# A change to a kernel

A Trainium2 kernel in raw Bass. Each change is traced through the code before it is run; then its result is given, and at the end why.

## The inputs

From the reference program:

~~~python
D_MODEL = 2048
BATCH = 1
SEQ = 256
DEPTH = 1
CHUNK = 64
D_MIX = D_MODEL
NORM_EPS = 1e-6
DSA_WIDTH = D_MIX // 2
DSA_HEAD_DIM = 128
DSA_HEADS = DSA_WIDTH // DSA_HEAD_DIM
IDX_HEADS = 16
IDX_DIM = 64
TOPK_MAX = 256
ROPE_THETA = 10000.0
RWKV_WIDTH = D_MIX - DSA_WIDTH
RWKV_HEAD_DIM = 64
RWKV_HEADS = RWKV_WIDTH // RWKV_HEAD_DIM
DECAY_LORA = 64
AICL_LORA = 64
GATE_LORA = 160
GN_EPS = 64e-5
N_GROUPS = 4
EXPERTS_PER_GROUP = 4
N_EXPERTS = N_GROUPS * EXPERTS_PER_GROUP
TOP_K_IN_GROUP = 2
D_EXPERT = 512
DSA_SPLITS = (DSA_WIDTH, DSA_WIDTH, DSA_WIDTH, IDX_HEADS * IDX_DIM, IDX_DIM, IDX_HEADS)
RWKV_SPLITS = (RWKV_WIDTH, DECAY_LORA, RWKV_WIDTH, RWKV_WIDTH, AICL_LORA, GATE_LORA)
DSA_COLS = sum(DSA_SPLITS)
RWKV_COLS = sum(RWKV_SPLITS)
IN_COLS = DSA_COLS + RWKV_COLS
A_HEADS = 8
A_EXPAND = 128
A_HEAD_V = 128
A_WIDTH = A_HEADS * A_EXPAND
A_CHUNK = 16
B_GROUPS = ((128, 1), (512, 4), (2048, 16))
B_HEADS_PER_GROUP = 4
B_HEAD_DIM = 64
C_WIDTH = 768
def setup_inputs(seed=0):
    out = dict(first_inputs(seed))
    for name, value in second_inputs(seed + 1).items():
        if name != "x":
            out[name + "_2"] = value
    return out
def setup_inputs(seed=0):
    import zlib
    import numpy as np
    out = dict(_drawn_inputs(seed))
    spreads = {}
    factors = {'q_gain': 7.277,
     'k_gain': 8.0,
     'k_k': 22.336,
     'k_a': 3.0,
     'ln_x_w': 6.824,
     'ln_x_b': 26.91,
     'b_route_group': 8.0,
     'b_route_expert': 29.315,
     'rel_bias_2': 49.662,
     'mix_norm_pre_2': 5.194,
     'mix_norm_post_2': 86.251,
     'b_gate_2': 37.926,
     'hgrn_norm_w_2': 53.989,
     'conv_b_2': 64.0,
     'conv_ln_g_2': 200.0,
     'conv_ln_b_2': 200.0,
     'mlp_norm_pre_2': 21.656,
     'mlp_norm_post_2': 88.651,
     'g_ffn': 4.797}
    for name, (base, spread) in spreads.items():
        noise = np.random.default_rng([zlib.crc32(name.encode()), seed]).standard_normal(out[name].shape)
        drawn = base * np.exp(spread * noise) if base else spread * noise
        out[name] = __import__('jax').numpy.asarray(drawn.astype(out[name].dtype))
    for name, factor in factors.items():
        out[name] = (out[name] * factor).astype(out[name].dtype)
    return out
~~~

## The kernel

This version passes the check below. Parts that the changes do not touch are left out, as marked.

~~~python
from contextlib import ExitStack
import numpy as np
import concourse.bass as bass
from concourse import mybir
F32 = mybir.dt.float32
F32R = mybir.dt.float32r
U32 = mybir.dt.uint32
ALU = mybir.AluOpType
ACT = mybir.ActivationFunctionType
AX = mybir.AxisListType
P = 128
D = 2048
S = 256
T = S // P
KT = D // P
RING = 8
FEW = 4
KC = 4
NB = 512
HD, NH = 128, 8
IH, ID = 16, 64
AW = NH * HD
RH, RN = 16, 64
TOPK = 64
QCH = 64
# ... lines 26 to 29 left out
W1 = IN1 // 24
NG, EPG = 4, 4
NE = NG * EPG
FE = 512
SLICES = 16
GH, GK = 8, 128
GW = GH * GK
BH, BD = 12, 64
# ... lines 38 to 40 left out
CT = CW // P
# ... lines 42 to 65 left out
        block = u // (2 * h) == w // (2 * h)
# ... lines 67 to 111 left out
        self.engine, self.sem, self.n = engine, sem, 0
# ... lines 113 to 122 left out
        self.loads, self.uses = [0] * RING, [0] * RING
    def packed(self, cols, slots):
        flat = self.buf[:].rearrange("p s k n -> p (s k n)")
        return flat[:, 0:slots * KC * cols].rearrange("p (s k n) -> p s k n", s=slots, n=cols)
    def load(self, sp, slot, src, k, cols=NB, view=None):
        sp.wait_ge(self.free[slot], k)
        dst = (self.buf if view is None else view)[:, slot, :, 0:cols]
        sp.dma_start(dst, src).then_inc(self.full[slot], 16)
    def first(self, sp, src, slots=RING, begin=0, view=None):
        for j in range(begin, slots):
            ap = src(0, j)
            self.load(sp, j, ap, self.loads[j] + 1, ap.shape[-1], view)
            self.loads[j] += 1
    def rest(self, sp, src, iters, body, slots=RING):
        per, base = body // slots, [n - 1 for n in self.loads]
        if iters > 1:
            with sp.Fori(0, iters - 1) as i:
                for j in range(slots, body + slots):
                    ap = src(i, j) if j < body else src(i + 1, j - body)
                    self.load(sp, j % slots, ap, i * per + (base[j % slots] + j // slots + 1), ap.shape[-1])
        for j in range(slots, body):
            ap = src(iters - 1, j)
            self.load(sp, j % slots, ap, base[j % slots] + (iters - 1) * per + j // slots + 1, ap.shape[-1])
        for n in range(slots):
            self.loads[n] = base[n] + iters * per
    def done(self, engine, j, i, body, slots=RING):
        engine.wait_ge(self.free[j % slots], i * (body // slots) + (self.uses[j % slots] + j // slots + 2))
    def used(self, iters, body, slots=RING):
        for n in range(slots):
            self.uses[n] += iters * body // slots
class Split:
    HALF = KC // 2
    def __init__(self, stage, ring, act, body, ready=None, slots=RING, width=NB, view=None):
        self.view = ring.buf if view is None else view
        self.ring, self.act, self.body, self.nc = ring, act, body, stage.chip.nc
        self.ready, self.slots = ready is not None, slots
        self.w = [stage.sb(f"w_{n}", [P, 4, self.HALF, width], F32R) for n in ("hi", "lo")]
        self.a = ready if self.ready else [stage.sb(f"a_{n}", [P, KT, S], F32R) for n in ("hi", "lo")]
# ... lines 161 to 165 left out
    def begin_scalar(self, sc, cols=lambda j: NB):
        for q in range(4):
            ks = slice(q * KC, (q + 1) * KC)
            self.nc.scalar.copy(self.a[0][:, ks], self.act[:, ks]).then_inc(self.act_hi, 1)
            if q < 2:
                self.hi(sc, q, 0, cols(q))
    def begin_vector(self, ve, cols=lambda j: NB):
        for q in range(4):
            ks = slice(q * KC, (q + 1) * KC)
            ve.wait_ge(self.act_hi, q + 1)
            self.nc.vector.tensor_tensor(self.a[1][:, ks], self.act[:, ks], self.a[0][:, ks].bitcast(F32),
                                         ALU.subtract).then_inc(self.act_lo, 1)
            if q < 2:
                self.lo(ve, q, 0, cols(q))
    def begin_tensor(self, pe):
        pe.sem_inc(self.half_used, 2)
# ... lines 182 to 189 left out
    def chunks(self, make, engine, i, first, last, cols=lambda j: NB):
        for j in range(first, last):
            make(engine, j, i, cols(j))
# ... lines 193 to 196 left out
    def done(self, engine, j, i=0):
        self.ring.done(engine, j, i, self.body, self.slots)
    def half_done(self, engine, j):
        engine.wait_ge(self.half_used, j + 3)
    def hi_half(self, sc, j, half, i, cols=NB):
        ring, slot = self.ring, j % self.slots
# ... lines 203 to 210 left out
    def hi(self, sc, j, i, cols=NB):
        for half in range(2):
            self.hi_half(sc, j, half, i, cols)
    def lo_half(self, ve, j, half, i, cols=NB):
# ... lines 215 to 218 left out
    def lo(self, ve, j, i, cols=NB):
        for half in range(2):
            self.lo_half(ve, j, half, i, cols)
    def use_half(self, pe, j, half, out, parts, k0, first, last, cols=NB, tiles=T, i=0):
# ... lines 223 to 233 left out
    def use(self, pe, j, i, out, parts, k0, first, last, cols=NB, tiles=T):
        if not self.ready:
            pe.wait_ge(self.act_lo, k0 // KC + 1)
        for half in range(2):
            self.use_half(pe, j, half, out, parts, k0, first and half == 0, last and half == 1, cols, tiles, i)
# ... lines 239 to 252 left out
def root(nc, x, y, asked, rooted):
    nc.scalar.wait_ge(asked, 1)
    nc.scalar.activation(y, x, ACT.Sqrt).then_inc(rooted, 1)
class Chip:
    def __init__(self, nc, ctx, dram):
        self.nc, self.dram = nc, dram
        self.psum = ctx.enter_context(nc.psum_tensor("psum", [P, 8, 512], F32))
        self.const = ctx.enter_context(nc.sbuf_tensor("const", [P, MAIN], F32))
        self.ring = Ring(nc, lambda n: ctx.enter_context(nc.semaphore(n)),
                         ctx.enter_context(nc.sbuf_tensor("ring", [P, RING, KC, NB], F32)))
        self.cols = ctx.enter_context(nc.sbuf_tensor("cols", [P, P], F32))
        self.warm = ctx.enter_context(nc.sbuf_tensor("warm", [P, 1], F32))
    def c(self, name):
        at, n = COL[name]
        return self.const[:, at:at + n]
    def warm_root(self):
        self.nc.scalar.activation(self.warm[:], self.c("ones")[:, 0:1], ACT.Sqrt)
class Stage:
    def __init__(self, chip, name):
        self.chip, self.name, self.ctx, self.sems = chip, name, ExitStack(), []
# ... lines 273 to 280 left out
    def sb(self, name, shape, dt=F32):
        return self.ctx.enter_context(self.chip.nc.sbuf_tensor(f"{self.name}_{name}", shape, dt))
    def sem(self, name):
        self.sems.append(self.chip.nc.alloc_semaphore(f"{self.name}_{name}"))
        return self.sems[-1]
    def steps(self, engine, name):
        return Steps(engine, self.sem(name))
CC = {}
# ... lines 289 to 294 left out
def load_parameters(chip, x, y, sums, zero, first_weights):
    nc, ring, d = chip.nc, chip.ring, chip.dram
    with Stage(chip, "par") as st:
        rows = st.sb("rows", [P, P])
        loaded, rows_in, turned, cleared = (st.sem(n) for n in ("loaded", "rows_in", "turned", "cleared"))
        x_in = [st.sem(f"x_in{t}") for t in range(T)]
        with nc.Block() as block:
            @block.sync
            def _(sp):
                src = d["x"][0].rearrange("(t p) n -> t p n", p=P)
                for t in range(T):
                    sp.dma_start(x[:, t], src[t]).then_inc(x_in[t], 16)
                ring.first(sp, first_weights, 3, 0, ring.packed(W1, FEW))
            @block.tensor
            def _(pe):
                for slot in range(RING):
                    pe.sem_inc(ring.free[slot], 1)
                pe.wait_ge(loaded, 16)
                pe.wait_ge(rows_in, 16 * len(CC))
                nc.tensor.transpose(chip.psum[:, 0, 0:NPAR], rows[0:NPAR, :],
                                    chip.c("ident")[0:NPAR, 0:NPAR]).then_inc(turned, 1)
            @block.vector
            def _(ve):
                nc.vector.memset(zero, 0.0).then_inc(cleared, 1)
                ve.wait_ge(turned, 1)
                nc.vector.tensor_copy(chip.cols[:, 0:NPAR], chip.psum[:, 0, 0:NPAR]).then_inc(cleared, 1)
            @block.scalar
            def _(sc):
                sc.dma_start(chip.const[:], d["consts"][:, 0:MAIN]).then_inc(loaded, 16)
# ... lines 324 to 328 left out
                sc.wait_ge(loaded, 16)
                chip.warm_root()
                for t in range(T):
                    sc.wait_ge(x_in[t], 16)
                    nc.scalar.activation(y[:, t], x[:, t], ACT.Square, accum_out=sums[:, t])
class Normed:
    def __init__(self, chip, st, x, y, sums, out, gain, shift=None):
        self.chip, self.x, self.y, self.sums, self.out, self.gain, self.shift = chip, x, y, sums, out, gain, shift
        self.mean, self.rs, self.tmp = (st.sb(f"n_{n}", [P, T]) for n in ("mean", "rs", "tmp"))
        self.dve, self.asked, self.rooted, self.scaled, self.turned, self.left, self.left2 = (
            st.sem(f"n_{n}") for n in ("dve", "asked", "rooted", "scaled", "turned", "left", "left2"))
        self.groups = KT // 2
    def bank(self, g):
        return self.chip.psum[:, 2 + g % 6]
    def root(self):
        root(self.chip.nc, self.mean[:], self.rs[:], self.asked, self.rooted)
# ... lines 345 to 354 left out
    def tensor(self, pe):
        nc = self.chip.nc
        for g in range(self.groups):
            pe.wait_ge(self.scaled, T * (g // 2 + 1))
            if g >= 6:
                pe.wait_ge((self.left, self.left2)[g % 2], (g - 6) // 2 + 1)
            turn(nc, pe, self.bank(g), self.chip.c("ident"),
                 [self.y[:, t, k * P:(k + 1) * P] for k in (2 * g, 2 * g + 1) for t in range(T)], self.turned)
# ... lines 363 to 395 left out
class Modulation:
    def __init__(self, chip, ctx):
        nc = chip.nc
        self.chip, self.used, self.loaded, self.left, self.start = chip, 0, 0, 0, 0
        self.row = ctx.enter_context(nc.sbuf_tensor("ada_row", [P, NB], F32))
        self.copied, self.stored = (ctx.enter_context(nc.semaphore(f"ada_{n}")) for n in ("copied", "stored"))
# ... lines 402 to 417 stand in the diff
        for j in range(self.SPARE):
# ... lines 419 to 446 stand in the diff
        self.loaded += RING
    def end(self, upto):
        ring, n = self.chip.ring, (upto - self.start) // RING
        ring.loads, ring.uses = [x + n - 1 for x in self.loads], [x + n for x in self.uses]
    def load(self, sp, upto):
        for j in range(self.loaded, upto):
            self.chip.ring.load(sp, j % RING, self.source(0, 0), self.loads[j % RING] + (j - self.start) // RING)
            self.loaded += 1
    def use(self, pe, n):
        ring, nc = self.chip.ring, self.chip.nc
        for j in range(self.used, self.used + n):
            part, k = divmod(j, KT)
            if k == 0 and part:
                pe.wait_ge(self.copied, part)
            pe.wait_ge(ring.full[j % RING], 16 * (self.uses[j % RING] + (j - self.start) // RING + 1))
# ... lines 462 to 464 left out
            mm.then_inc(ring.free[j % RING], 1)
        self.used += n
    def leave(self, sc):
        last = self.left * KT + KT - 1
        sc.wait_ge(self.chip.ring.free[last % RING], self.uses[last % RING] + (last - self.start) // RING + 2)
        self.row_out(sc)
    def row_out(self, sc):
        part, nc = self.left, self.chip.nc
        if part:
            sc.wait_ge(self.stored, 16 * part)
        nc.scalar.copy(self.row[:], self.bank(part)).then_inc(self.copied, 1)
        sc.wait_ge(self.copied, part + 1)
        to = self.chip.dram["mod"][0, part * D:(part + 1) * D].rearrange("(b n) -> b n", n=NB)
        sc.dma_start(to, self.row[0:P:32]).then_inc(self.stored, 16)
        self.left += 1
def row(ap):
    return ap.partition_broadcast(P).rearrange("p a n -> p (a n)")
def rwkv(chip, mixT, ada, next_weights):
    nc, d, bank = chip.nc, chip.dram, chip.psum
# ... lines 484 to 493 left out
    with Stage(chip, "rw") as st:
# ... lines 495 to 499 left out
        bonus, norm, stat, newton = (st.sb(n, [P, T, RH]) for n in ("bonus", "norm", "stat", "newton"))
        lam = st.sb("lam", [P, Q, 2 * T])
        mask = lambda n: masks[:, COL[n][0] - RW0:COL[n][0] - RW0 + H]
        part = lambda i, n=1: pool_[:, 2048 * i:2048 * (i + n)]
# ... lines 504 to 518 left out
        flat = lambda a: a.rearrange("p t n -> p (t n)")
# ... lines 520 to 528 left out
        (small_in, ups_in, gup_in, k_in, rows_in, r_in, rk_in, masks_in, v_in, dve, pool_dve, ones_in, mixed, small,
         turned, made, sig, asked, rooted, cum, gate_left, lam_made, exps, act, ready) = (st.sem(n) for n in (
# ... lines 531 to 540 left out
        with nc.Block() as block:
            @block.sync
            def _(sp):
# ... lines 544 to 558 left out
                sp.dma_start(cur[:, :, R0:R0 + AW], at(1, 0, AW)).then_inc(r_in, 16)
                sp.dma_start(prev[:, :, R0:R0 + AW], at(0, 0, AW)).then_inc(r_in, 16)
# ... lines 561 to 566 stand in the diff
                step = Steps(po, pool_dve)
                nc.gpsimd.memset(low[LW:LW + 1, 0:2], 1.0).then_inc(ones_in, 1)
# ... lines 569 to 579 left out
            def _(ve):
# ... lines 581 to 596 left out
                ve.sem_inc(asked, 1)
                ve.wait_ge(r_in, 48)
                shift(R0, AW)
                ve.wait_ge(rooted, 1)
# ... lines 601 to 678 left out
            def _(sc):
# ... lines 680 to 685 left out
                for j, dst in enumerate((sig_w, rate)):
                    for t in range(T):
# ... lines 688 to 698 stand in the diff
                c4 = bank[:, 0:4].rearrange("p (t b) n -> p t b n", t=T)
                two = lambda a: a.rearrange("p t (b n) -> p t b n", b=2)
                nc.scalar.activation(tmp, tmp, ACT.Exp).then_inc(act, 1)
                for dst, sign in ((fall, -1.0), (grow[:], 1.0)):
# ... lines 703 to 713 stand in the diff
                sc.dma_start(mu_v[:], mu_of(2 * AW + LW, AW)).then_inc(v_in, 16)
# ... lines 715 to 724 left out
                for c in range(2 * T):
# ... lines 726 to 728 left out
                    nc.scalar.copy(y[sp_, t].rearrange("p (q h c) -> p h q c", h=2, c=RN),
# ... lines 730 to 736 stand in the diff
                        mm = nc.tensor.transpose(bank[0:n, j, t * P:(t + 1) * P], cur[:, t, at_:at_ + n], chip.c("ident"))
# ... lines 738 to 758 left out
                for t in range(T):
# ... lines 760 to 764 left out
                    for b in range(2):
                        n = slice(b * 512, (b + 1) * 512)
# ... lines 767 to 773 stand in the diff
                                              sig_w[:, t, q * P:(q + 1) * P], chip.c("decay_all"), start=True, stop=True)
                mm.then_inc(lam_made, 1)
                ada.use(pe, 8)
                pe.wait_ge(lam_made, 2)
                pe.wait_ge(gate_left, 2)
                for f in range(16):
                    a, i = divmod(f, 4)
                    x = (kk[:], rate[:], r, k)[a]
# ... lines 782 to 787 stand in the diff
                    for j in range(4):
                        q, t = 2 * i + j // 2, j % 2
# ... lines 790 to 800 stand in the diff
                        for cp in range(2):
# ... lines 802 to 930 left out
        rows_in, dve, asked, rooted, ready, turned, left = (
            st.sem(n) for n in ("rows_in4", "dve4", "asked4", "rooted4", "ready4", "turned4", "left4"))
        with nc.Block() as block:
            @block.sync
# ... lines 935 to 942 stand in the diff
                step = Steps(ve, dve)
                step(nc.vector.tensor_reduce(stat[:], heads(y), AX.X, ALU.add))
                step(nc.vector.tensor_scalar(stat[:], stat[:], 1.0 / RN, None, ALU.mult))
                step(nc.vector.tensor_tensor(heads(y), heads(y), over(stat[:], 3, RN), ALU.subtract))
                step(nc.vector.tensor_tensor(sq[:], y, y, ALU.mult))
                step(nc.vector.tensor_reduce(stat[:], heads(sq[:]), AX.X, ALU.add))
# ... lines 949 to 951 left out
                step(nc.vector.tensor_tensor(heads(y), heads(y), over(norm[:], 3, RN), ALU.mult))
# ... lines 953 to 956 left out
                step(nc.vector.tensor_tensor(sq[:], y, gate[:], ALU.mult))
# ... lines 958 to 964 stand in the diff
                        kt, t = 2 * g + q // T, q % T
                        mm = nc.tensor.transpose(bank[:, g, q * P:(q + 1) * P], sq[:, t, kt * P:(kt + 1) * P], chip.c("ident"))
                    mm.then_inc(turned, 1)
# ... lines 968 to 1020 stand in the diff
    def __init__(self, chip, st):
        self.d = chip.dram
        self.w, self.b = st.sb("w", [P, KT, NG + NE]), st.sb("b", [P, NG + NE])
        self.masks = st.sb("masks", [P, NCONST - RT0])
        self.w_in, self.b_in, self.masks_in = (st.sem(n) for n in ("w_in", "b_in", "masks_in"))
    def load(self, sp):
        w, b, d = self.w, self.b, self.d
        sp.dma_start(w[:, :, 0:NG], d["w_route_group"][0].rearrange("(k p) n -> p k n", p=P)).then_inc(self.w_in, 16)
        sp.dma_start(w[:, :, NG:], d["w_route_expert"][0].rearrange("(k p) n -> p k n", p=P)).then_inc(self.w_in, 16)
        sp.dma_start(b[:, 0:NG], row(d["b_route_group"])).then_inc(self.b_in, 16)
        sp.dma_start(b[:, NG:], row(d["b_route_expert"])).then_inc(self.b_in, 16)
        sp.dma_start(self.masks[:], d["consts"][:, RT0:NCONST]).then_inc(self.masks_in, 16)
def normed_parts(chip, name, x, y, parts, gain, ada, inputs):
    nc, bank = chip.nc, chip.psum
    with Stage(chip, name) as st:
        mean, scale, tmp = st.sb("mean", [P, T]), st.sb("scale", [P, T]), st.sb("tmp", [P, T])
        summed, dve, asked, rooted, scaled, turned, hi_made, lo_made = (
            st.sem(n) for n in ("summed", "dve", "asked", "rooted", "scaled", "turned", "hi_made", "lo_made"))
        groups = KT // 2
        src = lambda k: bank[:, k // 2 % 4, k % 2 * S:(k % 2 + 1) * S]
        with nc.Block() as block:
            @block.sync
            def _(sp):
                inputs.load(sp)
                ada.load(sp, 96)
            @block.scalar
            def _(sc):
                for t in range(T):
                    nc.scalar.activation(y[:, t], x[:, t], ACT.Square, accum_out=mean[:, t:t + 1]).then_inc(summed, 1)
                root(nc, mean[:], scale[:], asked, rooted)
                for g in range(groups):
                    sc.wait_ge(turned, g + 1)
                    for k in (2 * g, 2 * g + 1):
                        ins = nc.scalar.activation(parts[0][:, k], src(k), ACT.Identity, scale=gain[:, k:k + 1])
                    ins.then_inc(hi_made, 1)
# ... lines 1056 to 1070 left out
            def _(pe):
                ada.use(pe, 8)
                pe.wait_ge(scaled, T)
                for g in range(groups):
                    if g >= 4:
                        pe.wait_ge(lo_made, g - 3)
                    for q in range(2 * T):
                        k, t = 2 * g + q // T, q % T
                        mm = nc.tensor.transpose(bank[:, g % 4, q * P:(q + 1) * P], y[:, t, k * P:(k + 1) * P],
                                                 chip.c("ident"))
                    mm.then_inc(turned, 1)
class Routing:
    def __init__(self, ctx, nc):
        sb = lambda n, s, dt=F32: ctx.enter_context(nc.sbuf_tensor(f"rt_{n}", s, dt))
        self.parts = [sb(f"a_{n}", [P, KT, S], F32R) for n in ("hi", "lo")]
        self.slot_parts = [sb(f"s_{n}", [P, KT, SLOTS], F32R) for n in ("hi", "lo")]
# ... lines 1087 to 1102 left out
def route(chip, y, rt, back, gain, ada, inputs, source):
    nc, d, bank = chip.nc, chip.dram, chip.psum
    N = NG + NE
    with Stage(chip, "route") as st:
        w, b, masks, w_in, b_in, masks_in = inputs.w, inputs.b, inputs.masks, inputs.w_in, inputs.b_in, inputs.masks_in
        w_parts = [st.sb(f"w_{n}", [P, KT, N], F32R) for n in ("hi", "lo")]
# ... lines 1109 to 1119 left out
        (w_hi, w_lo, made, copied, turned, dve, gone, exps, picked, counted, slotted, weighed,
         backs, gathered, hi_made, lo_made) = (
            st.sem(n) for n in ("w_hi", "w_lo", "made", "copied", "turned", "dve", "shifted",
# ... lines 1123 to 1127 left out
        spare = (5, 6, 7, 0)
        gather = lambda k: bank[:, spare[k % 4], 0:SLOTS]
        with nc.Block() as block:
            @block.sync
            def _(sp):
                sp.wait_ge(ordered, 1)
                chip.ring.first(sp, expert_chunk(sp, rt, source))
            @block.tensor
            def _(pe):
# ... lines 1137 to 1142 left out
                pe.wait_ge(copied, 1)
# ... lines 1144 to 1157 left out
                pe.wait_ge(ada.copied, 6)
# ... lines 1159 to 1278 left out
    nc, ring, bank, d = chip.nc, chip.ring, chip.psum, chip.dram
    n_up, one = 8, 12
    last = len(ROUNDS) - 1
    body = len(ROUNDS) * one
    base = lambda s: n_up + s * one
    rank = lambda s: ROUNDS[s][0]
    tiles = lambda s: T if rank(s) == 0 else 1
# ... lines 1286 to 1289 left out
        split = Split(st, ring, None, body, ready=rt.parts)
        heT = [st.sb(f"heT_{n}", [P, KC, S], F32R) for n in ("hi", "lo")]
# ... lines 1292 to 1303 left out
        flat = lambda k: bank[:, 4 + k].rearrange("p (k s) -> p k s", k=2)
# ... lines 1305 to 1307 left out
            def _(sp):
                chunk = expert_chunk(sp, rt, source)
                sp.wait_ge(ada.stored, 16 * 6)
                sp.dma_start(mod_rows, d["mod"][0:1].rearrange("a (r p) -> (a r) p", p=P)).then_inc(mod_in, 16)
                sp.dma_start(mod_bias, d["b_ada_2"].rearrange("a (r p) -> (a r) p", p=P)).then_inc(mod_in, 16)
                ring.rest(sp, chunk, 1, body)
                ring.first(sp, next_weights, FEW)
# ... lines 1315 to 1472 left out
    nc, ring, bank, d = chip.nc, chip.ring, chip.psum, chip.dram
    flat = act[:].rearrange("p (t k) s -> p t (k s)", t=T)
# ... lines 1475 to 1478 left out
    body, last = one * per, SLICES - 1
    rounds, left = divmod(last, per)
    pair = lambda b: 4 if b % 2 == 0 else 6
    base = lambda e: n_up + e * one
    at = lambda i, e, step, first: i * (per * step) + (e * step + first)
    with Stage(chip, "mlp") as st:
        split = Split(st, ring, act, body)
        n_sums = st.sb("n_sums", [P, T, 2])
        norm = Normed(chip, st, x, out, n_sums[:], act, gain, shift)
# ... lines 1488 to 1492 left out
        heT = [st.sb(f"heT_{n}", [P, KC, S], F32R) for n in ("hi", "lo")]
# ... lines 1494 to 1497 left out
        rows_in, dve, squared, asked, rooted, summed, stored = (
            st.sem(n) for n in ("rows_in", "dve", "squared", "asked", "rooted", "summed", "stored"))
# ... lines 1500 to 1673 left out
        mm = nc.tensor.transpose(bank[:, q * P:(q + 1) * P], x, ident)
# ... lines 1675 to 1677 left out
class Ticks:
    def __init__(self, *parts):
        self.now, self.parts = 0, [[part, next(part)] for part in parts]
    def __call__(self):
        for item in self.parts:
            while item[1] is not None and item[1] <= self.now:
                item[1] = next(item[0], None)
        self.now += 1
    def rest(self):
        while any(due is not None for _, due in self.parts):
            self()
# ... lines 1689 to 1701 left out
        self.chip = chip
# ... lines 1703 to 1717 left out
    def tensor(self, pe):
        yield 4
        pe.wait_ge(self.wide, 1)
        for h in range(BH):
            yield 4 + h
            if h >= 4:
                pe.wait_ge(self.vecs, h - 3)
            self.chip.nc.tensor.matmul(self.chip.psum[:, 4 + h % 4, 0:BVEC], self.tabw[:, h], self.hot[:, h // BGH],
                                       start=True, stop=True).then_inc(self.made, 1)
# ... lines 1727 to 1742 left out
        self.chip, self.start, self.stored = chip, start, stored
# ... lines 1744 to 1755 left out
        self.end = start + self.TAPS + 2 * CK
# ... lines 1757 to 1767 left out
        chip, nc, bank = self.chip, self.chip.nc, self.chip.psum
# ... lines 1769 to 1788 left out
        nc, bank = self.chip.nc, self.chip.psum
# ... lines 1790 to 1804 left out
        nc, bank, acc, step = self.chip.nc, self.chip.psum, self.acc, Steps(ve, self.dve)
# ... lines 1806 to 1812 left out
        n, done = step.n, CT // 2
# ... lines 1814 to 1850 left out
        self.chip, self.yT, self.start, self.stored = chip, yT, start, stored
# ... lines 1852 to 1865 left out
        self.stat, self.rs, self.nt = (tiled(rooms.flat(small + n * T * GH, T * GH), GH) for n in range(3))
# ... lines 1867 to 1874 left out
        self.after = start + self.FIRST + self.EACH * self.LEVELS
# ... lines 1876 to 1885 left out
        part = lambda j: d["proj2"][:, j * GW:(j + 1) * GW].rearrange("(t p) n -> p t n", p=P)
# ... lines 1887 to 1898 left out
        nc, bank = self.chip.nc, self.chip.psum
        for g, (src, _) in enumerate(self.turns):
# ... lines 1901 to 1941 left out
        nc, bank, step = self.chip.nc, self.chip.psum, Steps(sc, self.act)
# ... lines 1943 to 1950 left out
        for g, (_, dst) in enumerate(self.turns):
# ... lines 1952 to 1993 left out
        nc, bank, step = self.chip.nc, self.chip.psum, Steps(ve, self.dve)
# ... lines 1995 to 2088 left out
        self.chip, self.yT, self.start, self.stored = chip, yT, start, stored
# ... lines 2090 to 2109 left out
        part = lambda j: d["proj2"][:, 4 * GW + j * BW:4 * GW + (j + 1) * BW].rearrange("(t p) n -> p t n", p=P)
# ... lines 2111 to 2121 left out
        chip, nc, bank, n3 = self.chip, self.chip.nc, self.chip.psum, len(GROUPS)
# ... lines 2123 to 2125 left out
        for g, (src, _) in enumerate(self.turns):
# ... lines 2127 to 2171 left out
        nc, bank, n3 = self.chip.nc, self.chip.psum, len(GROUPS)
# ... lines 2173 to 2242 left out
def second_mixers(chip, x1, yT, gain, shift, sums, squares, weights, next_weights):
# ... lines 2244 to 2250 left out
    with Stage(chip, "mx") as st:
# ... lines 2252 to 2257 left out
        rooms.work = early.enter_context(nc.sbuf_tensor("mx_work", [P, n_work], F32))
# ... lines 2259 to 2446 left out
                def leave(b):
                    split.done(ve, (WO0 + b) * KC + KC - 1)
                    at = slice(b * NB, (b + 1) * NB)
                    for t in range(T):
                        nc.vector.tensor_tensor(mg.merged[:, t, at], bank[:, of_span(b % 3).start + t], mg.row[:, at],
                                                ALU.mult).then_inc(mg.left, 1)
# ... lines 2453 to 2506 left out
class SparseAttention:
    A, B, C, E = 46, 68, 104, 156
# ... lines 2509 to 2649 left out
    def scalar(self, sc):
# ... lines 2651 to 2653 left out
        def leave(g):
            sc.wait_ge(self.turned, g + 1 if g < IH // 4 else g + 2)
            nc.scalar.copy(self.turn_of(g)[1], wide(4 + g % 3)).then_inc(self.left, 1)
# ... lines 2657 to 2694 left out
        for m in range(len(self.pairs) + 2):
# ... lines 2696 to 2711 left out
            if 1 <= m <= len(self.pairs):
# ... lines 2713 to 2717 left out
                dst = self.probT[:, (m - 1) % 2].rearrange("p (j k) n -> p j k n", j=2)[:, :, 0:t + 1]
                nc.scalar.copy(dst, src).then_inc(self.pt_left, 1)
# ... lines 2720 to 2735 left out
    def vector(self, ve):
# ... lines 2737 to 2740 left out
        tick = self.A
# ... lines 2742 to 2768 left out
        def admit(t):
            for c in range(2):
                lo, adm = c * QCH, (2 * t + c + 1) * QCH
# ... lines 2772 to 2793 left out
        tick = self.C + 12
# ... lines 2795 to 2813 left out
        for m in range(len(self.pairs) + 1):
# ... lines 2815 to 2822 left out
            if m < len(self.pairs):
# ... lines 2824 to 2829 left out
                step(nc.vector.scalar_tensor_tensor(x, src, HD ** -0.5, over(self.barred[:, t, 0:keys(t)], 1, 2),
# ... lines 2831 to 2837 stand in the diff
    rows = dst[first_row:first_row + S].rearrange("(t p) (b n) -> b p t n", p=P, n=W1)
    pair = lambda n: slice(n % 2 * T, n % 2 * T + T)
    tiles = lambda a: a.rearrange("p (t n) -> p t n", t=T)
    flat = ring.buf[:].rearrange("p s k n -> p (s k n)")
    with Stage(chip, "in1") as st:
        split = Split(st, ring, actT, body, slots=FEW, width=W1, view=ring.packed(W1, FEW))
        norm = Normed(chip, st, tiles(pool[:, 0:T * D]), tiles(pool[:, T * D:]), sums, actT, gain)
        out = st.sb("out", [P, 2, T, W1])
        evicted, zeroed, conditioned = (st.sem(n) for n in ("evicted", "zeroed", "conditioned"))
        stored = [st.sem(f"stored{n}") for n in range(2)]
        def in_dram(engine, n):
            for q in range(2):
# ... lines 2850 to 2856 stand in the diff
                tick = Ticks(da.sync(sp), ada.spare_sync(sp))
                sp.dma_start(d["proj1"][0:1, DSA_COLS:IN1], qkT[0:1, 0:RW_COLS]).then_inc(zeroed, 16)
                ring.first(sp, weights, FEW, 3, split.view)
                for j in range(body):
                    tick()
                    m = j + FEW
                    if m < body:
                        ring.load(sp, m % FEW, weights(0, m), ring.loads[m % FEW] + m // FEW, W1, split.view)
                    tick()
                tick.rest()
                for n in range(FEW):
                    ring.loads[n] += body // FEW - 1
# ... lines 2869 to 2880 stand in the diff
                    n, c = divmod(j, KC)
# ... lines 2882 to 2891 left out
            def _(sc):
                tick = Ticks(da.scalar(sc), ada.spare_scalar(sc))
# ... lines 2894 to 2901 left out
                nc.scalar.activation(chip.cols[:, at:at + n], chip.cols[:, at:at + n], ACT.Silu).then_inc(conditioned, 1)
                for j in range(body):
                    n, c = divmod(j, KC)
                    for half in range(2):
# ... lines 2906 to 2909 left out
                        if c == KC - 1 and half == 1:
# ... lines 2911 to 2913 left out
                            nc.scalar.copy(out[:, n % 2], bank[:, pair(n), 0:W1]).then_inc(evicted, 1)
# ... lines 2915 to 2918 left out
            def _(ve):
                tick = Ticks(da.vector(ve))
                norm.factors(ve)
                for q in range(KC):
                    norm.scale(q)
                norm.parts_lo(ve, split, lambda: split.lo(ve, 0, 0, W1), lambda: split.lo(ve, 1, 0, W1))
                for j in range(body):
                    for half in range(2):
                        if j + 2 < body:
                            split.lo_half(ve, j + 2, half, 0, W1)
# ... lines 2929 to 2935 stand in the diff
    up = d["w_e_up"][0].rearrange("e (c k p) n -> e c p k n", p=P, k=KC)
# ... lines 2937 to 2968 left out
def program(nc, d):
    src = load_order(d)
    with ExitStack() as ctx:
        chip = Chip(nc, ctx, d)
        gain = lambda n: chip.cols[:, CC[n][0]:CC[n][0] + KT]
        actT = ctx.enter_context(nc.sbuf_tensor("actT", [P, KT, S], F32))
        ada = Modulation(chip, ctx)
        with Stage(chip, "pro") as st:
# ... lines 2977 to 2987 stand in the diff
        with ExitStack() as moe:
            rt = Routing(moe, nc)
            y = actT[:].rearrange("p (t k) s -> p t (k s)", t=T)
            with Stage(chip, "rin") as rin:
                inputs = RouteInputs(chip, rin)
                normed_parts(chip, "norm_ffn", x1, y, rt.parts, gain("g_ffn"), ada, inputs)
                he, sums = y[:, 0, 0:T * FE].rearrange("p (t n) -> p t n", t=T), y[:, 1]
# ... lines 2995 to 3012 left out
def declare(nc, arrays):
# ... lines 3014 to 3016 left out
    d["proj1"] = nc.dram_tensor("proj1", (S + 1, IN1), F32, kind="Internal").ap()
# ... lines 3018 to 3037 left out
~~~

## The check

Each version is built for the chip and then run in the instruction-level simulator with its race detector on. The run must end, and the outputs must be finite and agree with the reference within bounds. A version can fail by a data race, a semaphore race, a deadlock, NaN or inf, wrong values, a read of memory that it has not written, or a refusal by the build. The simulator fills memory that was never written with NaN and refuses most reads of bytes that still belong to an earlier tile.

## Change 1, to the kernel above

~~~diff
--- before.py
+++ after.py
@@ -402,16 +402,15 @@
         at = CC["c_2"][0]
         self.c = lambda k: chip.cols[:, at + k:at + k + 1].broadcast_to([P, 32])
         self.bank = lambda part: chip.psum[:, 7]
-    def source_next(self, i, j):
-        return self.source(i, self.SPARE + j)
     def source(self, i, j):
         part, k = divmod(self.loaded + j, KT)
         w = self.chip.dram["w_ada_2"][0]
         return w[k * P:(k + 1) * P, part * D:(part + 1) * D].rearrange("p (b n) -> p b n", n=NB)
     SPARE = 48
-    def spares(self, st, tiles, conditioned):
-        self.tiles, self.conditioned = tiles, conditioned
+    def spares(self, st, tiles):
+        self.tiles = tiles
         self.filled, self.spent = [st.sem(f"filled{n}") for n in range(2)], st.sem("spent")
+        self.base = self.used
     def spare_tick(self, j):
         return 9 + 15 * j // 4
     def spare_sync(self, sp):
@@ -419,28 +418,31 @@
             yield max(0, self.spare_tick(j - 2) + 1)
             if j >= 2:
                 sp.wait_ge(self.spent, j - 1)
-            sp.dma_start(self.tiles[j % 2], self.source(0, j)).then_inc(self.filled[j % 2], 16)
-    def spare_tensor(self, pe):
-        nc = self.chip.nc
+            self.spare_load(sp, j)
+    def spare_load(self, sp, j):
+        sp.dma_start(self.tiles[j % 2], self.source(0, j)).then_inc(self.filled[j % 2], 16)
+    def spare_use(self, pe, j):
+        nc, (part, k) = self.chip.nc, divmod(self.base + j, KT)
+        if k == 0 and part:
+            pe.wait_ge(self.copied, part)
+        pe.wait_ge(self.filled[j % 2], 16 * (j // 2 + 1))
+        for b in range(4):
+            mm = nc.tensor.matmul(self.bank(part)[32 * b:32 * b + 32], self.c(k), self.tiles[j % 2][:, b],
+                                  start=(k == 0), stop=(k == KT - 1))
+        mm.then_inc(self.spent, 1)
+    def spare_tensor(self, pe, conditioned):
         for j in range(self.SPARE):
-            part, k = divmod(j, KT)
             yield self.spare_tick(j)
             if j == 0:
-                pe.wait_ge(self.conditioned, 1)
-            if k == 0 and part:
-                pe.wait_ge(self.copied, part)
-            pe.wait_ge(self.filled[j % 2], 16 * (j // 2 + 1))
-            for b in range(4):
-                mm = nc.tensor.matmul(self.bank(part)[32 * b:32 * b + 32], self.c(k), self.tiles[j % 2][:, b],
-                                      start=(k == 0), stop=(k == KT - 1))
-            mm.then_inc(self.spent, 1)
+                pe.wait_ge(conditioned, 1)
+            self.spare_use(pe, j)
     def spare_scalar(self, sc):
         for part in range(self.SPARE // KT):
             yield self.spare_tick(part * KT + KT - 1) + 1
             sc.wait_ge(self.spent, part * KT + KT)
             self.row_out(sc)
-    def spared(self):
-        self.used = self.loaded = self.SPARE
+    def spared(self, n):
+        self.used = self.loaded = self.base + n
     def begin(self):
         ring = self.chip.ring
         self.loads, self.uses, self.start = list(ring.loads), list(ring.uses), self.loaded
@@ -561,6 +563,8 @@
                 sp.dma_start(mu[:, R0:R0 + AW], mu_of(0, AW)).then_inc(r_in, 16)
                 sp.dma_start(rows[:, 2], row(d["r_k"].rearrange("a h c -> a (h c)"))).then_inc(rk_in, 16)
                 sp.dma_start(masks[:], d["consts"][:, RW0:HG0]).then_inc(masks_in, 16)
+                chip.ring.first(sp, ada.source)
+                ada.begin()
                 ada.load(sp, 72)
             @block.gpsimd
             def _(po):
@@ -688,11 +692,11 @@
                         sc.wait_ge(made, 2 * j + t + 1)
                         nc.scalar.activation(dst[:, t].rearrange("p (b n) -> p b n", b=2),
                                              bank[:, 4:6] if j else bank[:, 2 * t:2 * t + 2], ACT.Sigmoid).then_inc(sig, 1)
+                root(nc, stat[:], norm[:], asked, rooted)
                 for t in range(T):
                     sc.wait_ge(made, 5 + t)
                     nc.scalar.copy(gate[:, t].rearrange("p (b n) -> p b n", b=2),
                                    bank[:, 4:6]).then_inc(gate_left, 1)
-                root(nc, stat[:], norm[:], asked, rooted)
                 sc.wait_ge(lam_made, 1)
                 nc.scalar.activation(lam[:].rearrange("p h c -> p (h c)"), bank[:, 6, 0:Q * 2 * T], ACT.Exp).then_inc(lam_made, 1)
                 sc.wait_ge(exps, 1)
@@ -703,11 +707,11 @@
                     for t in range(T):
                         ins = nc.scalar.activation(two(dst)[:, t], c4[:, t], ACT.Exp, scale=sign)
                     ins.then_inc(act, 1)
-                ada.leave(sc)
                 for f in range(12):
                     sc.wait_ge(xT_turned, f + 1)
                     nc.scalar.copy((aT, bT, rT)[f // 4][:, f % 4 * 2:f % 4 * 2 + 2],
                                    bank[:, 4 + f % 3].rearrange("p (k s) -> p k s", k=2)).then_inc(xT_act, 1)
+                ada.leave(sc)
                 sc.wait_ge(prod, 10)
                 sc.dma_start(tall(v), at(1, 2 * AW + LW, AW)).then_inc(v_in, 16)
                 sc.dma_start(tall(v_prev), at(0, 2 * AW + LW, AW)).then_inc(v_in, 16)
@@ -730,7 +734,6 @@
                                    bank[sp_, b:b + 2].rearrange("p h (q c) -> p h q c", c=RN)).then_inc(yo_left, 1)
             @block.tensor
             def _(pe):
-                ada.use(pe, 4)
                 pe.wait_ge(small, 2)
                 for j, (at_, n) in enumerate(((W0, LW), (A0, LA), (G0, P), (G0 + P, LG - P))):
                     for t in range(T):
@@ -767,7 +770,6 @@
                         nc.tensor.matmul(bank[:, 4 + b], low[:, 2, tt], gup[:, n], start=True, stop=False)
                         mm = nc.tensor.matmul(bank[:, 4 + b], low[0:LG - P, 3, tt], gup2[:, n], start=False, stop=True)
                     mm.then_inc(made, 1)
-                    ada.use(pe, 2)
                 for t in range(T):
                     for q in range(Q):
                         mm = nc.tensor.matmul(bank[:, 6, q * 2 * T + 2 * t:q * 2 * T + 2 * t + 2],
@@ -782,6 +784,7 @@
                     if i == 0:
                         pe.wait_ge(ready, a + 1)
                     if f == 15:
+                        ada.use(pe, 4)
                         pe.wait_ge(xT_dve, 1)
                     elif f >= 3:
                         pe.wait_ge(xT_act, f - 2)
@@ -790,11 +793,13 @@
                         mm = nc.tensor.transpose(bank[:, 4 + f % 3, j * P:(j + 1) * P], x[:, t, q * P:(q + 1) * P],
                                                  chip.c("ident"))
                     mm.then_inc(xT_turned, 1)
+                ada.use(pe, 4)
                 pe.wait_ge(xT_act, 12)
                 pe.wait_ge(xT_dve, 4)
-                pe.wait_ge(ada.copied, 4)
                 for f in range(8):
                     t, qh, kind = f // 4, f // 2 % 2, f % 2
+                    if f == 3:
+                        pe.wait_ge(ada.copied, 4)
                     if f >= 4:
                         pe.wait_ge(masked, f - 3)
                     for q in range(4 * qh, 4 * qh + 4):
@@ -935,8 +940,7 @@
             def _(sp):
                 sp.dma_start(lnr[:, 0], row(d["ln_x_w"])).then_inc(rows_in, 16)
                 sp.dma_start(lnr[:, 1], row(d["ln_x_b"])).then_inc(rows_in, 16)
-                ada.load(sp, 80)
-                ada.end(80)
+                ada.end(72)
                 chip.ring.first(sp, next_weights)
             @block.vector
             def _(ve):
@@ -958,7 +962,7 @@
                 ve.sem_inc(ready, 1)
             @block.tensor
             def _(pe):
-                ada.use(pe, 16)
+                ada.use(pe, 8)
                 pe.wait_ge(ready, 1)
                 for g in range(4):
                     for q in range(4):
@@ -968,53 +972,63 @@
             @block.scalar
             def _(sc):
                 root(nc, stat[:], norm[:], asked, rooted)
-                ada.leave(sc)
                 for g in range(4):
                     sc.wait_ge(turned, g + 1)
                     nc.scalar.copy(mixT[:, NH + 2 * g:NH + 2 * g + 2], bank[:, g].rearrange("p (k s) -> p k s", k=2)).then_inc(left, 1)
-def square_product(chip, st, act, weights, next_weights, load, begin, leave):
-    ring, bank = chip.ring, chip.psum
+def mix_output(chip, mixT, x1, ada, weights, next_weights):
+    nc, d, ring, bank = chip.nc, chip.dram, chip.ring, chip.psum
     body = KT // KC * (D // NB)
-    left = st.sem("left")
-    split = Split(st, ring, act, body)
     pair = lambda b: slice((b % 2) * T, (b % 2) * T + T)
-    with chip.nc.Block() as block:
-        @block.sync
-        def _(sp):
-            load(sp)
-            ring.rest(sp, weights, 1, body)
-            if next_weights is not None:
+    spare, begin = KT // 2, 3
+    with Stage(chip, "wout") as st:
+        x_in, left = st.sem("x_in"), st.sem("left")
+        split = Split(st, ring, mixT, body)
+        ada.spares(st, [st.sb(f"spare{n}", [P, 4, NB])[:] for n in range(2)])
+        with nc.Block() as block:
+            @block.sync
+            def _(sp):
+                sp.dma_start(x1[:], d["x"][0].rearrange("(t p) n -> p t n", p=P)).then_inc(x_in, 16)
+                for j in range(2):
+                    ada.spare_load(sp, j)
+                for j in range(RING, body):
+                    ring.load(sp, j % RING, weights(0, j), ring.loads[j % RING] + j // RING)
+                    if 2 <= j - begin - RING + 2 < spare:
+                        sp.wait_ge(ada.spent, j - begin - RING + 1)
+                        ada.spare_load(sp, j - begin - RING + 2)
+                for n in range(RING):
+                    ring.loads[n] += body // RING - 1
+                for j in range(body - begin - RING + 2, spare):
+                    sp.wait_ge(ada.spent, j - 1)
+                    ada.spare_load(sp, j)
+                ada.spared(spare)
                 ring.first(sp, next_weights)
-        @block.tensor
-        def _(pe):
-            split.begin_tensor(pe)
-            for j in range(body):
-                b, c = divmod(j, KC)
-                if c == 0 and b >= 2:
-                    pe.wait_ge(left, b - 1)
-                split.use(pe, j, 0, lambda t, b=b: bank[:, pair(b).start + t], split.parts,
-                          c * KC, c == 0, c == KC - 1)
-        @block.scalar
-        def _(sc):
-            split.begin_scalar(sc)
-            split.chunks(split.hi, sc, 0, 2, body)
-        @block.vector
-        def _(ve):
-            split.begin_vector(ve)
-            begin(ve)
-            for b in range(D // NB):
-                split.chunks(split.lo, ve, 0, b * KC + 2, min(b * KC + KC + 2, body))
-                ring.done(ve, b * KC + KC - 1, 0, body)
-                leave(slice(b * NB, (b + 1) * NB), bank[:, pair(b)]).then_inc(left, 1)
-    ring.used(1, body)
-def mix_output(chip, mixT, x1, weights, next_weights):
-    nc, d = chip.nc, chip.dram
-    with Stage(chip, "wout") as st:
-        x_in = st.sem("x_in")
-        def load_x(sp):
-            sp.dma_start(x1[:], d["x"][0].rearrange("(t p) n -> p t n", p=P)).then_inc(x_in, 16)
-        square_product(chip, st, mixT, weights, next_weights, load_x, lambda ve: ve.wait_ge(x_in, 16),
-                       lambda n, pair: nc.vector.tensor_tensor(x1[:, :, n], x1[:, :, n], pair, ALU.add))
+            @block.tensor
+            def _(pe):
+                split.begin_tensor(pe)
+                for j in range(body):
+                    b, c = divmod(j, KC)
+                    if c == 0 and b >= 2:
+                        pe.wait_ge(left, b - 1)
+                    split.use(pe, j, 0, lambda t, b=b: bank[:, pair(b).start + t], split.parts,
+                              c * KC, c == 0, c == KC - 1)
+                    if begin <= j < begin + spare:
+                        ada.spare_use(pe, j - begin)
+            @block.scalar
+            def _(sc):
+                split.begin_scalar(sc)
+                split.chunks(split.hi, sc, 0, 2, body)
+                sc.wait_ge(ada.spent, spare)
+                ada.row_out(sc)
+            @block.vector
+            def _(ve):
+                split.begin_vector(ve)
+                ve.wait_ge(x_in, 16)
+                for b in range(D // NB):
+                    split.chunks(split.lo, ve, 0, b * KC + 2, min(b * KC + KC + 2, body))
+                    ring.done(ve, b * KC + KC - 1, 0, body)
+                    n = slice(b * NB, (b + 1) * NB)
+                    nc.vector.tensor_tensor(x1[:, :, n], x1[:, :, n], bank[:, pair(b)], ALU.add).then_inc(left, 1)
+        ring.used(1, body)
 CAP, AT = (0, P, 86, 64), (0, 0, P, P + 86)
 SLOTS = AT[3] + CAP[3]
 class RouteInputs:
@@ -2831,7 +2845,7 @@
                                                     ALU.mult, ALU.add))
                 nc.vector.tensor_reduce(self.most[:, m % 4], x, AX.X, ALU.max, negate=True).then_inc(self.masked, 1)
 BLOCKS1 = [9, 10, 11, 12, 13] + list(range(9)) + list(range(14, 24))
-def first_stream(chip, pool, sums, qkT, actT, gain, weights, dst, first_row, ada, next_weights):
+def first_stream(chip, pool, sums, qkT, actT, gain, weights, dst, first_row, ada):
     nc, ring, d, bank = chip.nc, chip.ring, chip.dram, chip.psum
     blocks = len(BLOCKS1)
     body = blocks * KC
@@ -2850,7 +2864,7 @@
                 engine.wait_ge(stored[q], 16 * ((n + 1 - q) // 2))
         da = SparseAttention(chip, st, pool, flat[:, FEW * KC * NB:], qkT, actT, in_dram)
         ada.spares(st, (st.sb("spare", [P, 4, NB])[:],
-                        flat[:, FEW * KC * W1:FEW * KC * W1 + 4 * NB].rearrange("p (b n) -> p b n", n=NB)), conditioned)
+                        flat[:, FEW * KC * W1:FEW * KC * W1 + 4 * NB].rearrange("p (b n) -> p b n", n=NB)))
         with nc.Block() as block:
             @block.sync
             def _(sp):
@@ -2869,12 +2883,11 @@
                     split.done(sp, body - FEW + n)
                 sp.wait_ge(ada.spent, ada.SPARE)
                 sp.wait_ge(da.ov_left, len(da.pairs))
-                ring.first(sp, next_weights)
                 sp.wait_ge(zeroed, 16)
                 in_dram(sp, blocks)
             @block.tensor
             def _(pe):
-                tick = Ticks(da.tensor(pe), ada.spare_tensor(pe))
+                tick = Ticks(da.tensor(pe), ada.spare_tensor(pe, conditioned))
                 split.begin_tensor(pe)
                 norm.tensor(pe)
                 for j in range(body):
@@ -2929,7 +2942,7 @@
                         tick()
                 tick.rest()
         ring.used(1, body, FEW)
-        ada.spared()
+        ada.spared(ada.SPARE)
 def load_order(d):
     win, wout = weight_blocks(d["w_in"][0], W1), weight_blocks(d["w_out"][0], NB)
     gate = d["w_e_gate"][0].rearrange("e (c k p) n -> e c p k n", p=P, k=KC)
@@ -2977,11 +2990,10 @@
             pool, qkT, sums0 = st.sb("pool", [P, 2 * T * D]), st.sb("qkT", [P, 2 * NH * S]), st.sb("sums", [P, T, 1])
             tiles = lambda n: pool[:, n * T * D:(n + 1) * T * D].rearrange("p (t n) -> p t n", t=T)
             load_parameters(chip, tiles(0), tiles(1), sums0, qkT[0:1, 0:RW_COLS], src["win"])
-            first_stream(chip, pool, sums0[:], qkT, actT, gain("g_mix"), src["win"], d["proj1"], 1, ada, ada.source_next)
-        ada.begin()
+            first_stream(chip, pool, sums0[:], qkT, actT, gain("g_mix"), src["win"], d["proj1"], 1, ada)
         rwkv(chip, actT, ada, src["wout"])
         x1 = ctx.enter_context(nc.sbuf_tensor("x1", [P, T, D], F32))
-        mix_output(chip, actT, x1, src["wout"], ada.source)
+        mix_output(chip, actT, x1, ada, src["wout"], ada.source)
         ada.begin()
         modc = ctx.enter_context(nc.sbuf_tensor("modc", [P, 6 * KT], F32))
         squares = ctx.enter_context(nc.sbuf_tensor("squares", [P, T, D // NB], F32))
~~~

### Trace

1. Hunks in order.
   - Modulation: `source_next` goes. `spares` drops `conditioned` and records `self.base = self.used`. `spare_load` and `spare_use` are split out, and `spared(n)` sets `base + n`.
   - rwkv sync: `ring.first(sp, ada.source)` and `ada.begin()` now stand before `ada.load(sp, 72)`.
   - rwkv scalar: `root` moves ahead of the gate copies, and `ada.leave` moves after the 12 xT copies.
   - rwkv tensor: uses of 4 and 2+2 go. Uses of 4 appear at f == 15 and after the loop. The `copied` wait moves to f == 3.
   - rwkv last stage: `ada.load(sp, 80)` goes, `end(72)`, `use(8)`, and no `leave`.
   - `square_product` is folded into `mix_output`, which gains two 8 KiB spare tiles, 8 spare chunks on bank 7 and a `row_out`.
   - first_stream: the `next_weights` prefetch goes, and `conditioned` is passed to `spare_tensor`. Callers are adapted.

2. Counters into rwkv. In first_stream base = used = 0, and `spared(48)` leaves used = loaded = 48 with left = 3. `ring.first` calls `source(0, j)` with loaded = 48, so it fetches chunks 48..55, as `source_next` did. `begin()` then copies loads, sets start = 48 and makes loaded 56. It runs in the sync function, printed ahead of the scalar and tensor functions that read `self.uses` and `self.start`. The order of those bodies is the order of capture.

3. Ring values. With W1 blocks, body = 24*4 = 96, so slots 0..3 have 24 loads and 24 uses, and slots 4..7 have none. The first ada load of slot 0 waits free >= 25, which is 1 + 24. Chunk 56 waits 25 + 1 = 26, met by the use of chunk 48. Chunk 48's use waits full >= 16*25. Chunk 71 in slot 7 waits free >= 1 + 2 = 3, which is 1 plus the uses of 55 and 63. All agree.

4. Does the fresh load overwrite sparse-attention scratch in ring slots 4..7? The load now lies in a later Block than those accesses. The sync engine also still waits `ada.spent` 48 and `da.ov_left` before leaving first_stream. Only the issue time moved later.

5. Tensor uses in rwkv: 8 after `lam_made`, 4 at f == 15, 4 after the loop. That is 48..63, exactly part 3, with start at k = 0 (chunk 48, `copied` >= 3 already true) and stop at 63. Bank 7 is its target. The surrounding transposes use `4 + f % 3`, banks 4..6, and the gate uses 4 and 5.

6. Could the moved `leave` make a cycle? It waits for slot 7, free >= uses 0 + 15//8 + 2 = 3, which is chunk 63. That chunk follows f == 15. PE at f = 14 needs `xT_act` >= 12. The scalar engine makes those 12 copies before `leave`, each needing only `xT_turned` up to 12. PE then passes f = 15 on `xT_dve` and issues chunks 60..63. Their loads wait only on uses 52..55, already done. Scalar then copies bank 7 and raises `copied` to 4. No cycle.

7. The wait now at f == 3: do f = 0, 1, 2 touch bank 7? The output line is left out. The guard `if f >= 4: pe.wait_ge(masked, f - 3)` gives a rotation of four, and banks 4..6 are the ones just freed by `xT_act` and `xT_dve`. That fits bank 7 being first met at f = 3. Nothing printed contradicts it, but the proof is in an unseen line.

8. `root` moved earlier: scalar waits `asked` before it raises `gate_left`. The vector engine issues `ve.sem_inc(asked, 1)` before its r_in wait and shift. If something before that needed the gate copies there would be a hang, and lines 581-596 are left out. PE needs `gate_left` for its second gate and before the transposes, both downstream. The printed lines show no return edge.

9. Last rwkv stage. `use(8)` takes 64..71, part 4 with k = 0..7, and waits `copied` >= 4, raised by the leave above. `end(72)`: n = 3, so slot 0 loads = 25 + 2 = 27 and uses = 24 + 3 = 27. The next `first` waits free >= 28 = 1 + 27. Good.
   Bank 7 stays half accumulated. Transposes after it write `bank[:, g]`, g 0..3, and mix_output uses pairs 0..3. The Trainium skill's PSUM page confines a first matmul's clearing of written bits to its own bank and quadrants, so bank 7's bits survive and chunk k = 8 with start false adds.

10. mix_output spare loads. base = 72 and loaded = 72, so `source(0, j)` gives 72..79. Indices 0 and 1 load at once. In the ring loop, j = 8, 9, 10 give index -1, 0, 1 and load nothing. j = 11 gives index 2 with `spent` >= 1. j = 13 gives index 4 with `spent` >= 3. j = 15 gives index 6 with `spent` >= 5. The tail is `range(7, 8)`: index 7 with `spent` >= 6. Every index i waits i - 1, so tile i % 2 has been read and each `filled` has one DMA in flight.

11. PE side: after chunk 3 index 0, after chunk 7 index 4, after chunk 10 index 7. Does sync stall PE? Load 11 needs slot 3 released by chunk 3, then spent 1 from index 0. Load 13 needs chunk 5 and spent 3 (index 2, at chunk 5), and feeds index 4 at chunk 7. Load 15 needs chunk 7 and spent 5 (index 4, at chunk 7). Chunks 8..10 are loaded at j = 8..10, ahead of those waits. Progress holds.

12. The ring wait was `base + j//8 + 1` with base = loads - 1, that is loads + 1. Now `ring.loads + j // RING` is loads + 1. Loads then rise by 1, equal to the old base + 2. The waits match.

13. `spared(8)` runs in sync tracing and sets used = loaded = 80. `spare_use` reads base, not used, so PE still uses part 4, k 8..15, with stop at k = 15. The following `first(sp, ada.source)` begins at 80, and `begin()` sets start 80. normed_parts uses 80.., waiting `copied` >= 5.

14. Scalar: `wait_ge(ada.spent, 8)` then `row_out` with left = 4. `stored` >= 64 holds from four earlier stores, and `copied` becomes 5. Matmuls complete in order per the Trainium skill's TensorE page, so spent 8 covers all bank 7 writes. PE's remaining writes are in banks 0..3. Six rows in all are stored, matching `16 * 6`.

15. Operands: tiles [128, 4, 512] F32 match the source view, and `[:, b]` is 512 columns within a bank. The vector add reads one PSUM input. Space: ring 64, actT 16, x1 16, row 2, split 64, spares 16 make 178 KiB plus `cols`, `warm` and the constants, whose width is left out, so the total cannot be formed. Printed users of the removed names are all adapted.

16. Weighing. Every printed count closes. The riskiest new access is the second half of part 4 accumulating on bank 7 across a stage boundary; `self.base = self.used` (72) and the banks 0..3 in `pair` close it. The residue is the unseen bank of f = 0..2 and the vector lines before `asked`. The forecast is that the version passes.

Verdict before the run: it passes the check (chance of passing: 85 in 100).

### Result

The version passed the check.

## Why change 1 passed

A near version deadlocked:

~~~text
DeadlockException: Deadlock detected!
simulate(): machine quiescent with 35 timeline(s) still parked — deadlock:
  core 0 I-7851: parked on SemWait { wait: SyncWait { sync_type: semaphore, id: 114, ant_name: Some("slot6_free"), wait_mode: sem_ge_imm, wait_value: Some(5), wait_reg: None }, receive_overhead_ns: 0 }
  core 0 I-8058: parked on SemWait { wait: SyncWait { sync_type: semaphore, id: 232, ant_name: Some("wout_filled0"), wait_mode: sem_ge_imm, wait_value: Some(32), wait_reg: None }, receive_overhead_ns: 29 }
[cut]
~~~

From that version to this one:

~~~diff
--- before.py
+++ after.py
@@ -991,6 +991,12 @@
                 for j in range(2):
                     ada.spare_load(sp, j)
-                ring.rest(sp, weights, 1, body)
-                for j in range(2, spare):
+                for j in range(RING, body):
+                    ring.load(sp, j % RING, weights(0, j), ring.loads[j % RING] + j // RING)
+                    if 2 <= j - begin - RING + 2 < spare:
+                        sp.wait_ge(ada.spent, j - begin - RING + 1)
+                        ada.spare_load(sp, j - begin - RING + 2)
+                for n in range(RING):
+                    ring.loads[n] += body // RING - 1
+                for j in range(body - begin - RING + 2, spare):
                     sp.wait_ge(ada.spent, j - 1)
                     ada.spare_load(sp, j)
~~~

The easiest place to break was the sync queue of `mix_output`. PE reaches spare index i right after chunk i + 3, so its load must be issued before any sync wait that needs a later chunk.

The near version ran `ring.rest(sp, weights, 1, body)` first. Its load 14 waits `slot6_free` at 4 + 1 = 5, which only PE's use of chunk 6 can supply. PE runs spare index 2 after chunk 5, and that waits `filled0` at 16 * (2 // 2 + 1) = 32. The second fill of that tile stood behind load 14 on sync. These are the two waits in the message, `slot6_free` 5 and `wout_filled0` 32, and they form a cycle.

Here `ada.spare_load(sp, j - begin - RING + 2)` follows ring load 11 for index 2. It needs chunk 3 and `spent` 1, both earlier on PE than index 2. In general index i follows ring load i + 9, which needs chunk i + 1, and waits `spent` i - 1, reached after chunk i + 1. The tail load, index 7, needs `spent` 6, reached after chunk 8.

The rule comes from the code and the message: a wait on one in-order queue holds everything issued after it.

The trace in hindsight. The forecast was right. Steps 10 and 11 decided it: they recount the interleaved loads and show that sync never waits for a chunk behind the spare use it must feed. Step 16 ranks the bank 7 accumulation as the main risk, while the near version's run points to the order step 11 had closed. Step 7 (the bank of f = 0..2) and step 8 (the vector lines before `asked`, and the "second gate" wait) rested on left-out lines; step 15 could not total the space. The pass settles these for the build and simulator only. The order on a chip was not run.

To carry over. When a second load stream with its own buffers is added to a queue that also feeds a ring, list for each load the consumer step its preceding waits need, and check that this step comes before the consumer's wait for that load.
